# A change to a kernel

A Trainium2 kernel in raw Bass. Each change is traced through the code before it is run; then its result is given, and at the end why.

## The inputs

From the reference program:

~~~python
D_MODEL = 1024
BATCH = 1
SEQ = 512
DEPTH = 2
N_MIXERS = 2
N_A_LAYERS = (DEPTH + 1) // 2
N_B_LAYERS = DEPTH // 2
RMS_EPS = 1e-6
LRU_WIDTH = D_MODEL
LRU_HEADS = 4
LRU_BLOCK = LRU_WIDTH // LRU_HEADS
CONV_WIDTH = 4
LRU_C = 8.0
RWKV_HEAD = 64
RWKV_HEADS = D_MODEL // RWKV_HEAD
DECAY_LORA = 64
AAA_LORA = 64
GATE_LORA = 128
RWKV_GN_EPS = 64e-5
MEM_LEN = 256
MEM_HEADS = 4
MEM_HEAD_DIM = D_MODEL // MEM_HEADS
D_FF = 4 * D_MODEL
DEPTH_2 = 1
N_MEM = 256
EPS = 1e-6
HEAD_DIM = 64
DIL_PATTERNS = ((128, 1), (512, 4), (2048, 16))
N_GROUPS = len(DIL_PATTERNS)
ATTN_SLOTS = 4
ATTN_HEADS = N_GROUPS * ATTN_SLOTS
ATTN_WIDTH = ATTN_HEADS * HEAD_DIM
ATTN_OUT = ATTN_SLOTS * HEAD_DIM
ROT_DIM = HEAD_DIM // 4
ROPE_THETA = 500000.0
CONV_WIDTH_2 = 768
CONV_K = 3
MEM_HEAD_DIM_2 = 128
MEM_WIDTH = MEM_HEADS * MEM_HEAD_DIM_2
N_BRANCH = 3
IN_COLS = sum(IN_SIZES)
IN_SPLITS = tuple(int(c) for c in np.cumsum(IN_SIZES)[:-1])
N_EXPERT_GROUPS = 4
EXPERTS_PER_GROUP = 8
def setup_inputs(seed=0):
    out = dict(first_inputs(seed))
    for name, value in second_inputs(seed + 1).items():
        if name != "x":
            out[name + "_2"] = value
    return out
def setup_inputs(seed=0):
    import zlib
    import numpy as np
    out = dict(_drawn_inputs(seed))
    spreads = {}
    factors = {'a_gate_b': 7.372,
     'b_w1': 8.0,
     'b_w2': 8.0,
     'b_gn_b': 8.0,
     'g_mem_2': 8.0,
     'g_qn_attn_2': 8.0,
     'g_kn_attn_2': 8.0,
     'g_qn_mem_2': 8.0,
     'g_kn_mem_2': 8.0,
     'b_router_group_2': 33.897,
     'b_router_expert_2': 42.78,
     'g_ffn_2': 5.077}
    for name, (base, spread) in spreads.items():
        noise = np.random.default_rng([zlib.crc32(name.encode()), seed]).standard_normal(out[name].shape)
        drawn = base * np.exp(spread * noise) if base else spread * noise
        out[name] = __import__('jax').numpy.asarray(drawn.astype(out[name].dtype))
    for name, factor in factors.items():
        out[name] = (out[name] * factor).astype(out[name].dtype)
    return out
~~~

## The kernel

This version passes the check below. Parts that the changes do not touch are left out, as marked.

~~~python
from contextlib import ExitStack
import numpy as np
import concourse.bass as bass
from concourse import mybir
F32 = mybir.dt.float32
I32 = mybir.dt.int32
F32R = mybir.dt.float32r
U32 = mybir.dt.uint32
ALU = mybir.AluOpType
ACT = mybir.ActivationFunctionType
AX_X = mybir.AxisListType.X
P = 128
D = 1024
T = 512
DT = D // P
TT = T // P
# ... lines 17 to 26 left out
DECAY = float(np.exp(np.float32(-0.5)))
# ... lines 28 to 30 left out
EF = 512
CAP = 64
# ... lines 33 to 39 stand in the diff
    cols, at = {}, 0
    for name, n in [
# ... lines 42 to 49 left out
PCOL, NPAR = param_columns()
def const_columns():
    cols, width = {}, {}
    for region, name, n in [
        ("all", "ident", 128), ("all", "ones", 128), ("all", "blk", 128),
        ("B", "reset", 512), ("B", "gmask", 512),
# ... lines 56 to 62 stand in the diff
    return cols, width
CCOL, CWIDTH = const_columns()
def constants():
    c = {r: np.zeros((P, w), np.float32) for r, w in CWIDTH.items()}
    def put(name, a):
        region, at, n = CCOL[name]
        c[region][:, at:at + n] = a
    i = np.arange(P)
    put("ident", np.eye(P))
    put("ones", 1.0)
    put("blk", (i[:, None] // HD == i[None] // HD))
    put("reset", (np.arange(T) % CH != 0)[None].repeat(P, 0))
# ... lines 75 to 85 left out
    inv = np.float32(500000.0) ** (-np.arange(0, 16, 2, dtype=np.float32) / np.float32(16))
    put("inv", np.where(d < 16, inv[d % 8], 0.0)[:, None])
    put("ropeon", (d < 16)[:, None])
    put("ropeoff", (d >= 16)[:, None])
    put("tri", i[:, None] < i[None])
    same_class = i[None] - i[:, None]
    put("m1", np.concatenate([np.where(np.abs(4 * same_class + c) <= 64, 0.0, -BIG)
                              for c in range(-3, 4)], 1))
    put("m23", np.concatenate([np.where(np.abs(same_class) <= 64, 0.0, -BIG),
                               np.where(same_class % 4 == 0, 0.0, -BIG)], 1))
    put("tie", (64.0 - np.arange(32))[None].repeat(P, 0))
    put("extra", np.arange(NX)[None].repeat(P, 0))
    put("first", (CAP * np.arange(32))[None].repeat(P, 0))
# ... lines 99 to 104 stand in the diff
                 after=None, split=False):
        self.split = split
        self.name, self.src, self.cols, self.kind, self.evac = name, src, cols, kind, evac
# ... lines 108 to 112 left out
        self.after = after
# ... lines 114 to 123 left out
SHARED = {
# ... lines 125 to 143 left out
                        "sine_ready"],
    "heads_products": ["key_summed", "head_summed", "rotated", "scale_spread"],
# ... lines 146 to 160 stand in the diff
def program(nc, a, out, phases, known):
    ctx = ExitStack()
    with ctx:
# ... lines 164 to 170 left out
        def mark(name, key, by=1):
            s = sem(name)
            given[GROUP.get(name, name)] += by
            assert (name, key) not in marked, (name, key)
            marked[name, key] = given[GROUP.get(name, name)]
            return s, by
        def at(name, key):
            if known is None:
                return sem(name), 1
            v = known[name, key]
            return at(*v) if isinstance(v, tuple) else (sem(name), v)
        def sb(name, shape, dt=F32):
            return ctx.enter_context(nc.sbuf_tensor(name, shape, dt))
# ... lines 184 to 189 left out
        X = sb("X", [P, DT, T])
# ... lines 191 to 200 left out
        SC, SCP = both("SC", [P, 6, T])
        SQ = SC[:, 0:2, :]
        TMP = SC[:, 2:4, :]
        RS = SC[:, 4, :]
        LW = SC[:, 5, :]
        LB = sb("LB", [P, 2, T])
        comp = sb("comp", [P, 56])
        Pc = sb("Pc", [P, 8, T // CH])
        small = sb("small", [P, 256])
        eps_sb = sb("eps_sb", [P, 8])
        BK = ctx.enter_context(nc.psum_tensor("product_banks", [P, 4, T], F32))
        banks = [BK[:, i, :] for i in range(4)]
# ... lines 213 to 221 stand in the diff
        flat = Wr.rearrange("p r n -> p (r n)")
        def tile(n, k=None):
            return A[:, n, :] if k is None else A[:, n:n + k, :]
        def pc(name, j=0, n=1):
            first, _ = PCOL[name]
            return par[:, first + j:first + j + n]
        def cc(name, a0=0, n=None):
            r, first, m = CCOL[name]
            return con[r][:, first + a0:first + a0 + (m if n is None else n)]
# ... lines 231 to 247 left out
        def memory_plan(i, tag, after=None):
# ... lines 249 to 309 left out
        for tag in ("a0", "a1_"):
            if tag + "q" in by_name:
                q0 = tile0[tag + "q"]
                late, first = tiles[q0 + 7], tiles[q0 + 8:q0 + 10]
# ... lines 314 to 357 left out
        for name, free in (("w_o", ("rb_kept", (TT - 1, 7))), ("cx", ("masked", (NU_ - 1, 1)))):
            if name in split0:
                first = next(s for s in range(split0[name], len(split_uses)) if parts_slot[s] == 2)
# ... lines 361 to 372 left out
        def weights_high(act, upto):
            for s in range(highs[0], min(upto + 1, len(split_uses))):
                g = split_from[s][0]
                act.wait_ge(*at(f"weights_in_slot{g % RING}", g))
# ... lines 377 to 408 left out
        def load_weights(sp, names=None):
            g = 0
            for L in plan:
                for n, c in enumerate(L.chunks):
                    if g >= RING:
                        sp.wait_ge(*at(*chunk_uses[g - RING]))
                    if L.after:
                        sp.wait_ge(*at(*L.after))
# ... lines 417 to 419 left out
                    sp.dma_start(dst, src).then_inc(*mark(f"weights_in_slot{g % RING}", g, 16))
# ... lines 421 to 429 left out
        def slot_of(pe, name, n, kk, ww):
            g = chunk0[name] + n
            pe.wait_ge(*at(f"weights_in_slot{g % RING}", g))
# ... lines 433 to 526 left out
        def await_product(eng, name, t):
            eng.wait_ge(*at("products_done", (name, t)))
# ... lines 529 to 574 left out
        def norm_sum(pe, n, first=0, last=DT - 1, width=T):
# ... lines 576 to 676 left out
        def link(dve, ins):
            chain[0] += 1
            ins.then_inc(sem("vector_step"), 1)
            dve.wait_ge(sem("vector_step"), chain[0])
# ... lines 681 to 691 left out
        def lru_act(act):
# ... lines 693 to 725 left out
            for j in range(8):
# ... lines 727 to 732 left out
                nc.scalar.activation(tile(24 + j), tile(24 + j), ACT.Exp,
                                     scale=small[:, 16 + j:17 + j]).then_inc(
# ... lines 735 to 746 left out
            for j in range(8):
                ps = take_product(act, "w_out", j, ahead=(j < 7))
                branch_square(act, "l0o", j, ps[:, :], bias=pc("b_out", j))
                nc.scalar.activation(tile(24 + j), ps[:, :], ACT.Identity, scale=gain(0, 1)(j),
                                     bias=small[:, 24 + j:25 + j]).then_inc(
# ... lines 752 to 842 left out
        def value_rows(tag, m, c0, n):
            first = 12 if tag == "c" else 52
# ... lines 845 to 899 left out
        def softmax_act(act, tag, h, scale):
# ... lines 901 to 903 left out
            for q in range(TT):
                nc.scalar.activation(probs(h)[:, q, :], scores[:, q, :], ACT.Exp,
                                     bias=small[:, 32 + 4 * (h % 2) + q:33 + 4 * (h % 2) + q],
                                     scale=scale,
                                     accum_out=small[:, 40 + 4 * (h % 2) + q:41 + 4 * (h % 2) + q]).then_inc(
# ... lines 909 to 979 left out
        def softmax_max_dve(dve, tag, h, scale):
            m0 = 32 + 4 * (h % 2)
# ... lines 982 to 1103 left out
        def own_max_dve(dve, h):
            m0 = 32 + 4 * (h % 2)
# ... lines 1106 to 1110 left out
        def own_exp_act(act, h):
# ... lines 1112 to 1114 left out
            for q in range(TT):
                nc.scalar.activation(probs(h)[:, q, :], scores[:, q, :], ACT.Exp,
                                     bias=small[:, 32 + 4 * (h % 2) + q:33 + 4 * (h % 2) + q],
                                     scale=query_scale(h, q),
                                     accum_out=small[:, 40 + 4 * (h % 2) + q:41 + 4 * (h % 2) + q]).then_inc(
# ... lines 1120 to 1198 left out
        def rope_pe(pe, n):
# ... lines 1200 to 1208 left out
            pe.matmul((B6, B7)[n % 2][:, :], cc("rot"), tile(i), start=True, stop=True).then_inc(
# ... lines 1210 to 1285 left out
        def dil_mask_dve(dve, i):
# ... lines 1287 to 1291 left out
            for g, (a0, w, mask) in enumerate(((0, T, cc("m1", (3 - n) * P, T)),
                                               (T, 2 * P, cc("m23")))):
                nc.vector.tensor_tensor_reduce(
                    out=unit_scores(i)[:, a0:a0 + w], in0=score_banks(i)[:, a0:a0 + w], in1=mask,
                    scale=1.0, scalar=-3e38, op0=ALU.add, op1=ALU.max,
                    accum_out=small[:, c0 + g:c0 + g + 1]).then_inc(*mark("masked", (i, g)))
# ... lines 1298 to 1314 left out
        def dil_exp_act(act, i):
            c0 = 64 + 8 * (i % 3)
            act.wait_ge(*at("dil_max_ready", i))
            nc.scalar.activation(unit_scores(i), unit_scores(i), ACT.Exp,
                                 bias=small[:, c0 + 4:c0 + 5], scale=0.125,
                                 accum_out=small[:, c0 + 5:c0 + 6]).then_inc(
# ... lines 1321 to 1428 left out
        def second_dve(dve):
            if "B" not in phases:
                memory_norm(dve, "c")
            nc.vector.memset(small[:, 254:255], 0.0).then_inc(*mark("residual_free", 0))
# ... lines 1433 to 1476 left out
            for b in range(3):
                for j in range(8):
                    dve.wait_ge(*at("products_read_by_act", (f"gate{b}", j)))
# ... lines 1480 to 1500 left out
        lbf = LB.rearrange("p a t -> p (a t)")
        tmf = TMP.rearrange("p a t -> p (a t)")
# ... lines 1503 to 1522 left out
        HR = flat[:, 0:4096].rearrange("p (m n) -> p m n", m=TT)
        XR = H.rearrange("p a t -> p (a t)")[:, 0:4096].rearrange("p (m n) -> p m n", m=TT)
        XS = [flat[:, 4096 + 1024 * s:5120 + 1024 * s] for s in range(2)]
# ... lines 1526 to 1528 left out
        YR = [flat[:, 2048 + 1024 * s:3072 + 1024 * s] for s in range(2)]
        def onehot_dve(dve, shifted, n, dst):
            v = TIEV[:, :, 0:n]
            link(dve, nc.vector.tensor_scalar(v, shifted, 0.0, None, ALU.is_equal))
            link(dve, nc.vector.tensor_tensor(
                v, v, cc("tie", 0, n)[:, None, :].broadcast_to([P, 4, n]), ALU.mult))
            link(dve, nc.vector.tensor_reduce(TIEM, v, AX_X, ALU.max))
            link(dve, nc.vector.tensor_tensor(dst, v, TIEM[:, :, None].broadcast_to([P, 4, n]),
                                              ALU.is_equal))
# ... lines 1538 to 1544 stand in the diff
        def gained_act(act, t):
            act.wait_ge(*at("products_read_by_dve", ("wout2", t)))
            nc.scalar.activation(hn(t), X[:, t, :], ACT.Copy, scale=pc("g_ffn", t)).then_inc(
                *mark("gained_ready", t))
            if 3 <= t < DT - 1:
                act.wait_ge(*at("squares_added", ("h2", t - 2)))
            nc.scalar.activation(square_of_row(t), X[:, t, :], ACT.Square).then_inc(
                *mark("squares_ready", ("h2", t)))
        def row_squares_dve(dve, t):
            dve.wait_ge(*at("squares_ready", ("h2", t)))
            if t > 1:
                dve.wait_ge(*at("squares_added", ("h2", t - 1)))
            nc.vector.tensor_tensor(LW, square_of_row(t), LW, ALU.add).then_inc(
                *mark("squares_added", ("h2", t)))
# ... lines 1559 to 1571 left out
        def route_dve(dve):
# ... lines 1573 to 1615 left out
            link(dve, nc.vector.tensor_reduce(NB, TMPB.rearrange("p c n -> p n c"), AX_X, ALU.add))
            link(dve, nc.vector.tensor_tensor_scan(BEND, ones[:, 0:32], NB, 0.0, ALU.mult, ALU.add))
            link(dve, nc.vector.tensor_tensor(BST, BEND, NB, ALU.subtract))
            link(dve, nc.vector.tensor_tensor(JUMP, BST, cc("beyond"), ALU.add))
            ranks = S2[:, 1, 0:128].rearrange("p (m n) -> p m n", m=4)
            link(dve, nc.vector.tensor_scalar(OVER, ranks, float(CAP), float(CAP), ALU.is_ge,
                                              ALU.mult))
            link(dve, nc.vector.tensor_tensor(
                OVER, OVER, JUMP[:, None, :].broadcast_to([P, 4, 32]), ALU.mult))
            link(dve, nc.vector.tensor_tensor(
                DEST, ranks, cc("first")[:, None, :].broadcast_to([P, 4, 32]), ALU.add))
            link(dve, nc.vector.tensor_tensor(DEST, DEST, OVER, ALU.add))
# ... lines 1628 to 1635 stand in the diff
            link(dve, ins)
            for m in range(TT):
                ins = nc.vector.scalar_tensor_tensor(
                    out=FIRST[:, m, :], in0=cc("place"), scalar=DSUMS[1][:, m:m + 1],
                    in1=FIRST[:, m, :], op0=ALU.is_equal, op1=ALU.add)
            ins.then_inc(*mark("first_places_ready", 0))
            link(dve, nc.vector.tensor_tensor(
                CMP, BEND[:, None, :].broadcast_to([P, NX, NE]),
                cc("extra")[:, :, None].broadcast_to([P, NX, NE]), ALU.is_le))
            link(dve, nc.vector.tensor_reduce(BF_, CMP, AX_X, ALU.add))
            link(dve, nc.vector.tensor_scalar(BF_, BF_, float(P), cc("row"), ALU.mult, ALU.add))
            nc.vector.tensor_copy(wrow[:, 0:NX], BF_).then_inc(*mark("extras_known", 0))
            dve.wait_ge(*at("margin_exp_ready", 0))
            link(dve, nc.vector.tensor_reduce(SMG, EXG, AX_X, ALU.add))
            link(dve, nc.vector.tensor_scalar(wts[:, 0:4], EX, 1.0, None, ALU.add))
# ... lines 1651 to 1656 stand in the diff
                                 bias=eps_col(EPS)).then_inc(*mark("row_root_ready", 0))
            def rows(key, dst, **kw):
                for m in range(TT):
                    for g in range(2):
                        act.wait_ge(*at("turned", (key, m, g)))
                        nc.scalar.activation(dst[:, m, g * 512:(g + 1) * 512],
                                             (B6, B7)[g][:, :], ACT.Copy,
                                             **{n: v(m) for n, v in kw.items()}).then_inc(
                            *mark("rows_ready", (key, m, g)))
            act.wait_ge(*at("row_scale_ready", 0))
            rows("h2", HR, scale=lambda m: RSC[:, m:m + 1])
# ... lines 1668 to 1681 left out
        def route_pe(pe):
            pe.wait_ge(*at("squares_added", ("h2", DT - 2)))
            row_sums_pe(pe, LW, False)
            router_pe(pe, DT - 1)
            pe.wait_ge(*at("squares_ready", ("h2", DT - 1)))
# ... lines 1687 to 1689 left out
            for m in range(TT):
                for k in range(m + 1):
                    pe.matmul(S2[:, 1, 32 * m:32 * m + 32], ones if k < m else cc("tri"),
# ... lines 1693 to 1696 left out
            turn_rows_pe(pe, xt, "xr", lambda m, g: [("rows_ready", ("xr", m - 1, g) if m else
                                                      ("h2", 3, g))])
        def first_rows_pe(pe):
            pe.wait_ge(*at("first_places_ready", 0))
            pe.wait_ge(*at("rows_ready", ("xr", TT - 1, 1)))
            for k in range(8):
                for m in range(TT):
                    mm = pe.matmul((B6, B7)[k // 4][:, (k % 4) * P:(k % 4 + 1) * P],
# ... lines 1705 to 1727 stand in the diff
        STAGES = [("gate", 0), ("up", 0)]
        for b in range(1, len(PAIRS)):
            STAGES += [("gate", b), ("up", b), ("down", b - 1)]
        STAGES += [("down", len(PAIRS) - 1)]
        LOADS = [(kind, b, h) for kind, b in STAGES for h in range(halves(b))]
        LOAD_AT = {key: g for g, key in enumerate(LOADS)}
        def unit_slot(key):
            place = (2, 3, 4, 5, 6, 0, 1, 7)[LOAD_AT[key] % RINGW]
            return X[:, :, :] if place == 7 else A[:, 8 * place:8 * place + 8, :]
        def unit_rows(key):
            v = unit_slot(key)
            return v.rearrange("p (k a) t -> p k (a t)", k=4) if key[0] == "down" else v
        def unit_ready(pe, key):
            who = "extra" if PAIRS[key[1]][0] == "extra" else "unit"
            pe.wait_ge(*at(f"{who}_loaded{LOAD_AT[key] % RINGW}", key))
# ... lines 1743 to 1746 left out
        def slot_free(eng, key):
            g = LOAD_AT[key]
            if g >= RINGW:
                kind, b, _ = LOADS[g - RINGW]
                eng.wait_ge(*at("unit_used", (kind, b)))
            elif "C" in phases:
                eng.wait_ge(*at(*SLOT_FREE[g]))
        EXPERT_W = {"gate": a.w_gate_2[0], "up": a.w_up_2[0], "down": a.w_down_2[0]}
        def load_main(sp, key):
            kind, b, h = key
            slot_free(sp, key)
            e = 2 * PAIRS[b][1] + h
            src = EXPERT_W[kind][e].rearrange("(p k) n -> p k n", p=P)
            sp.dma_start(unit_rows(key), src).then_inc(
                *mark(f"unit_loaded{LOAD_AT[key] % RINGW}", key, 16))
        def load_extra(pool, key):
            kind, b, h = key
            slot_free(pool, key)
            x = 2 * PAIRS[b][1] + h
            src = EXPERT_W[kind].rearrange("e (p k) n -> (e p) (k n)", p=P)
            pool.indirect_dma_start(
                out=unit_slot(key).rearrange("p k t -> p (k t)"), out_offset=None, in_=src,
# ... lines 1769 to 1793 stand in the diff
            for g in range(2):
                for i in range(4):
                    mm = pe.transpose((B6, B7)[g][:, i * P:(i + 1) * P],
                                      XS[b % 2][:, 4 * g + i:D:DT], ident)
            mm.then_inc(*mark("pair_rows_turned", b))
        def pair_product_pe(pe, kind, b):
            for h in range(halves(b)):
                unit_ready(pe, (kind, b, h))
            for k in range(8):
                for h in range(halves(b)):
                    r = slice(CAP * h, CAP * h + CAP)
                    mm = pe.matmul(BK[r, 0 if kind == "gate" else 1, :],
                                   XT[b % 2][:, k * P + CAP * h:k * P + CAP * h + CAP],
                                   unit_rows((kind, b, h))[:, k, :], start=(k == 0),
                                   stop=(k == 7))
            mm.then_inc(*mark("unit_used", (kind, b)))
        def pair_gate_pe(pe, b):
# ... lines 1811 to 1813 left out
            else:
                pe.wait_ge(*at("rows_known", 0))
# ... lines 1816 to 1827 left out
        def pair_down_pe(pe, b):
# ... lines 1829 to 1831 left out
            if b:
                pe.wait_ge(*at("pair_output_ready", (b - 1, 1)))
# ... lines 1834 to 1841 left out
            mm.then_inc(*mark("unit_used", ("down", b)))
        def experts_pe(pe):
            last = len(PAIRS) - 1
            first_rows_pe(pe)
            for b in range(len(PAIRS)):
# ... lines 1847 to 1849 left out
                if b < last:
# ... lines 1851 to 1854 left out
            hidden_turn_pe(pe, last)
            pair_down_pe(pe, last)
        def pair_rows_act(act, b):
            act.wait_ge(*at("pair_rows_turned", b))
            if b >= 2:
                act.wait_ge(*at("unit_used", ("up", b - 2)))
# ... lines 1861 to 1874 stand in the diff
            act.wait_ge(*at("hidden_turned", b))
            if b >= 2:
                act.wait_ge(*at("unit_used", ("down", b - 2)))
            nc.scalar.activation(HT[b % 2], S2[:, 0, :], ACT.Copy).then_inc(
                *mark("hidden_turned_ready", b))
        def pair_out_act(act, b):
            act.wait_ge(*at("unit_used", ("down", b)))
            if b >= 2:
                act.wait_ge(*at(f"pair_stored{b % 2}", b - 2))
# ... lines 1884 to 1892 stand in the diff
            for b in range(len(PAIRS)):
                pair_silu_act(act, b)
                if b:
                    hidden_turn_act(act, b - 1)
                if b < last:
# ... lines 1898 to 1900 left out
            hidden_turn_act(act, last)
            pair_out_act(act, last)
        def experts_dve(dve):
            for b in range(len(PAIRS)):
                dve.wait_ge(*at("silu_ready", b))
                dve.wait_ge(*at("unit_used", ("up", b)))
                nc.vector.tensor_tensor(HROW[b % 2], BK[:, 1, :], HROW[b % 2], ALU.mult).then_inc(
# ... lines 1908 to 1929 stand in the diff
                        in1=XR[:, m, :], op0=ALU.mult, op1=ALU.add)
                    if k == 0:
                        link(dve, ins)
                    else:
                        ins.then_inc(*mark("token_done", m))
        def store_sp(sp):
            for m in range(TT):
                sp.wait_ge(*at("token_done", m))
                sp.dma_start(out[m * P:(m + 1) * P, :], XR[:, m, :]).then_inc(
                    *mark(f"output_stored{m}", 0, 16))
            for m in range(TT):
                sp.wait_ge(*at(f"output_stored{m}", 0))
        def memory_ahead(tag):
            return tag == "m1" and "C" in phases
        def mlp_act(act, i, tag, prev):
            early_parts_act(act, tag + "n", gain(i, 4), x_ready(prev), arena(40))
            for h in range(2):
                up = f"{tag}up{h}"
                def rectified(j):
                    z = tile(40 + j % 4)
                    act.wait_ge(*at("products_read_by_dve", (up, j)))
                    alink(act, nc.scalar.activation(z, z, ACT.Square))
                    high_part(act, (up, j), high(j), z, [])
                for j in range(16):
                    take_product(act, up, j)
                    if h == 0 and j == SIDE - 1:
                        norm_root(act, tag + "n")
                        for t in range(SIDE - 1):
# ... lines 1958 to 1965 stand in the diff
                    norm_root(act, "cm", width=M)
                if h == 0:
# ... lines 1968 to 1991 left out
        def mlp_dve(dve, i, tag):
            norm_rstd(dve, tag + "n")
            for h in range(2):
                up, down = f"{tag}up{h}", f"{tag}down{h}"
                for j in range(17):
                    if j < 16:
                        ps = await_product(dve, up, j)
# ... lines 1999 to 2046 left out
        def mix_act(act, m):
            i, name = MIX[m]
            for t in range(8):
# ... lines 2050 to 2053 left out
                nc.scalar.activation(mixbuf(m, t), hn(t), ACT.Copy,
                                     scale=comp[:, i * 8 + t:i * 8 + t + 1]).then_inc(
# ... lines 2056 to 2070 stand in the diff
                kw = {} if bias is None else {"bias": pc(bias, j)}
                nc.scalar.activation(dst(j), ps[0:rows, :], func, **kw).then_inc(
                    *mark("products_read_by_act", (name, j)))
        def rwkv_act(act, prev):
# ... lines 2075 to 2081 stand in the diff
            mix_act(act, 2)
            take(act, "w1", lambda j: LW[0:64, :], ACT.Tanh, n=1, rows=64)
# ... lines 2084 to 2088 left out
            take(act, "a1", lambda j: LB[0:64, 0, :], ACT.Copy, n=1, rows=64)
            mix_act(act, 5)
            take(act, "a2", arena(32), ACT.Sigmoid, "a0")
            take(act, "g1", lambda j: LB[:, 1, :], ACT.Sigmoid, n=1)
# ... lines 2093 to 2111 left out
            for j in range(8):
# ... lines 2113 to 2123 left out
                nc.scalar.activation(Pc[:, j, :], tile(40 + j)[:, CH - 1:T:CH], ACT.Copy).then_inc(
# ... lines 2125 to 2408 left out
        def chunk_dve(dve, tl, c):
# ... lines 2410 to 2419 left out
            for g in range(2):
# ... lines 2421 to 2426 left out
                nc.vector.tensor_tensor(new, new, Pc[:, 4 * g:4 * g + 4, n:n + 1]
                                        .broadcast_to([P, 4, HD]), ALU.mult).then_inc(
# ... lines 2429 to 2440 left out
        def rwkv_pe(pe):
# ... lines 2442 to 2448 left out
            for m, (i, name) in enumerate(MIX):
# ... lines 2450 to 2453 left out
                first = {"r": "r", "w": "w1", "k": "k_", "a": "a1", "v": "v_", "g": "g1"}[name]
# ... lines 2455 to 2472 left out
            for tl in range(TT):
                rows_pe(pe, tl)
                pe.wait_ge(*at("rows_ready", (tl, 2, 1)))
# ... lines 2476 to 2487 left out
        def rows_pe(pe, tl):
            for n, src in enumerate((AT_, BT_, KT_)):
                for g in range(2):
                    if n:
                        pe.wait_ge(*at("rows_ready", (tl, n - 1, g)))
                    elif tl == 0:
                        pe.wait_ge(*at("rows_ready", ("v", TT - 1, g)))
# ... lines 2495 to 2498 left out
        def turn_pe(pe, src, ready, _, key):
            for m in range(TT):
                for g in range(2):
                    for r in ready(g):
                        pe.wait_ge(*at(*r))
                    if m:
                        pe.wait_ge(*at("rows_ready", (key, m - 1, g)))
# ... lines 2506 to 2509 left out
        def rwkv_dve(dve):
# ... lines 2511 to 2514 left out
            nc.vector.memset(small[:, 255:256], 0.0).then_inc(*mark("complements_ready", 0))
# ... lines 2516 to 2685 left out
        def _(sp):
            for i in range(4):
                sp.dma_start(X[:, 2 * i:2 * i + 2, :], a.xT[:, 2 * i:2 * i + 2, :]).then_inc(
                    *mark(f"loaded_x{i}", 0, 16))
# ... lines 2690 to 2695 stand in the diff
            pool.dma_start(par[:, :], a.par).then_inc(*mark("loaded_par", 0, 16))
            pool.dma_start(con["all"][:, :], a.conall).then_inc(*mark("loaded_conall", 0, 16))
# ... lines 2698 to 2725 left out
            if "C" in phases:
# ... lines 2727 to 2733 left out
                pool.dma_start(tile(20).bitcast(I32), pos).then_inc(
# ... lines 2735 to 2739 left out
                pool.dma_start(BR[:, 0:4], a.b_router_group_2.broadcast_to([P, 4])).then_inc(
                    *mark("loaded_router_bias", 0, 16))
                pool.dma_start(BR[:, 4:36], a.b_router_expert_2.broadcast_to([P, 32])).then_inc(
                    *mark("loaded_router_bias2", 0, 16))
                for n in ("cq", "qa", "ka", "cx", "cc", "cb", "gate0", "gate1", "gate2", "wout2"):
                    split_weights(pool, n)
            if "D" in phases:
                third_uses = [s for s in range(len(split_uses)) if parts_slot[s] == 2]
# ... lines 2748 to 2761 stand in the diff
                lru_act(act)
                attend_act(act, 0, "a0", "l0o", 1.0 / 16, 4, 2, None, None, None)
                mlp_act(act, 0, "m0", "a0x")
# ... lines 2765 to 2773 left out
            if phases[-1] == "C":
                act.wait_ge(*at("products_read_by_dve", ("wout2", 7)))
                act.dma_start(out, X[:, :, :]).then_inc(*mark("output_stored", 0, 16))
                act.wait_ge(*at("output_stored", 0))
            elif phases[-1] != "D":
                act.wait_ge(*at("residual_ready", ({"A": "m0x", "B": "m1x"}[phases[-1]], 7)))
                act.dma_start(out, X[:, :, :]).then_inc(*mark("output_stored", 0, 16))
                act.wait_ge(*at("output_stored", 0))
# ... lines 2782 to 2798 left out
        def _(dve):
            if "D" in phases:
                nc.vector.memset(LB[:, :, :], 0.0).then_inc(*mark("zeros_set", 0))
# ... lines 2802 to 2849 left out
def kernel(**inputs):
# ... lines 2851 to 2854 left out
    def build(known):
        nc = bacc.Bacc("TRN2", target_bir_lowering=False, num_devices=1)
        a = SimpleNamespace(**{n: nc.dram_tensor(f"in_{n}", v.shape, mybir.dt.from_np(v.dtype),
                                                 kind="ExternalInput").ap()
# ... lines 2859 to 2865 left out
    got = r.results[0]["out_dram"]
# ... lines 2867 to 2869 left out
~~~

## The check

Each version is built for the chip and then run in the instruction-level simulator with its race detector on. The run must end, and the outputs must be finite and agree with the reference within bounds. A version can fail by a data race, a semaphore race, a deadlock, NaN or inf, wrong values, a read of memory that it has not written, or a refusal by the build. The simulator fills memory that was never written with NaN and refuses most reads of bytes that still belong to an earlier tile.

## Change 1, to the kernel above

~~~diff
--- before.py
+++ after.py
@@ -33,7 +33,8 @@
 NX = 2 * T // (CAP + 1)
 NPAIR = NE // 2
 XPAIR = (NX + 1) // 2
-NROW = (NPAIR + XPAIR) * P
+NCOL = NPAIR + XPAIR
+NO_ROW = 65536.0
 UNIT = 8 * T
 RINGW = 8
 def param_columns():
@@ -56,7 +57,7 @@
         ("C", "rot", 128), ("C", "inv", 1), ("C", "ropeon", 1), ("C", "ropeoff", 1),
         ("C", "m1", 896), ("C", "m23", 256),
         ("D", "tri", 128), ("D", "tie", 32), ("D", "extra", NX), ("D", "first", 32),
-        ("D", "beyond", 32), ("D", "row", 1), ("D", "place", 128),
+        ("D", "beyond", 32), ("D", "row", 1), ("D", "place", 128), ("D", "token", 8),
     ]:
         cols[name] = (region, width.get(region, 0), n)
         width[region] = width.get(region, 0) + n
@@ -99,6 +100,7 @@
     put("beyond", (NE - 1.0 - np.arange(32))[None].repeat(P, 0))
     put("row", i[:, None])
     put("place", i[None].repeat(P, 0))
+    put("token", i[:, None] + P * np.arange(8)[None] - NO_ROW)
     return c
 class Lin:
     def __init__(self, name, src, cols, k=D, kind="chan", evac="act", w=None, rows=TT,
@@ -146,15 +148,16 @@
     "branches_by_act": ["branch_scaled", "projected"],
     "routing_by_vector": ["row_scale_ready", "group_shifted", "margin_ready", "choices_ready",
                           "extras_known", "rows_known", "first_places_ready", "hidden_ready",
-                          "token_done"],
+                          "row_ids_ready", "token_done"],
     "routing_by_scalar": ["gained_ready", "row_root_ready", "group_exp_ready", "margin_exp_ready"],
     "routing_sums": ["router_done", "row_squares_summed"],
     "routing_products": ["ranks_done"],
     "experts_by_scalar": ["pair_rows_ready", "silu_ready", "hidden_turned_ready",
                           "pair_output_ready"],
     "experts_products": ["pair_rows_turned", "hidden_turned"],
-    **{f"tokens_moved{j}": [f"scattered{j}", f"gathered{j}"] for j in range(8)},
-    **{f"sync_moved{j}": [f"weights_in_slot{j}", f"output_stored{j}"] for j in range(TT)},
+    **{f"tokens_moved{j}": [f"id_scattered{j}", f"outputs_loaded{j}"] for j in range(8)},
+    **{f"sync_moved{j}": [f"weights_in_slot{j}", f"h2_stored{j}", f"output_stored{j}"]
+       for j in range(TT)},
     "parts_by_vector": ["part_source_ready", "low_part_ready"],
 }
 GROUP = {kind: group for group, kinds in SHARED.items() for kind in kinds}
@@ -213,9 +216,13 @@
         wts = sb("wts", [P, 8])
         rows_of = sb("rows_of", [P, 8], I32)
         wrow = sb("wrow", [P, 16], I32)
+        row_ids = sb("row_ids", [P, NCOL])
+        from_row = sb("from_row", [P, NCOL], I32)
+        to_row = sb("to_row", [P, NCOL], I32)
         if "D" in phases:
-            xs_dram = nc.dram_tensor("expert_rows", (NROW, D), F32, kind="Internal").ap()
-            ys_dram = nc.dram_tensor("expert_outputs", (NROW, D), F32, kind="Internal").ap()
+            h2_dram = nc.dram_tensor("token_rows", (T, D), F32, kind="Internal").ap()
+            id_dram = nc.dram_tensor("row_ids_table", (P * NCOL, 1), F32, kind="Internal").ap()
+            ys_dram = nc.dram_tensor("expert_outputs", (2 * T, D), F32, kind="Internal").ap()
         S2 = ctx.enter_context(nc.psum_tensor("score_banks", [P, 2, T], F32))
         B6 = ctx.enter_context(nc.psum_tensor("turn_bank", [P, T], F32))
         B7 = ctx.enter_context(nc.psum_tensor("stat_bank", [P, T], F32))
@@ -1538,7 +1545,11 @@
         def wide(v, n):
             return v[:, :, None].broadcast_to([P, 4, n])
         RSC = small[:, 240:244]
-        DSUMS = [lbf[:, 1000:1004], lbf[:, 1004 + NX:1008 + NX]]
+        DS = tmf[:, 992:1000]
+        DSUMS = [DS[:, 4 * k:4 * k + 4] for k in range(2)]
+        COLUMN, PLACE = tmf[:, 1000:1008], tmf[:, 1008:1016]
+        STEPS = tmf[:, 0:8 * (NCOL - 1)].rearrange("p (j c) -> p j c", j=8)
+        SROW, GROW = tmf[:, 192:192 + NCOL], tmf[:, 224:224 + NCOL]
         FIRST = SQ[:, 0, :].rearrange("p (m r) -> p m r", m=TT)
         def square_of_row(t):
             return LW if t == 0 else SQ[:, 1, :] if t == DT - 1 else (B6, B7)[t % 2][:, :]
@@ -1628,8 +1639,15 @@
             for k in range(2):
                 link(dve, nc.vector.tensor_tensor(oe[k], oe[k], DEST, ALU.mult))
                 link(dve, nc.vector.tensor_reduce(DSUMS[k], oe[k], AX_X, ALU.add))
-                link(dve, nc.vector.tensor_copy(rows_of[:, 4 * k:4 * k + 4], DSUMS[k]))
-            nc.vector.memset(small[:, 253:254], 0.0).then_inc(*mark("rows_known", 0))
+            link(dve, nc.vector.tensor_scalar(PLACE, DS, CAP / P, None, ALU.mult))
+            link(dve, nc.vector.tensor_tensor(
+                STEPS, PLACE[:, :, None].broadcast_to([P, 8, NCOL - 1]),
+                cc("first")[:, None, 1:NCOL].broadcast_to([P, 8, NCOL - 1]), ALU.is_ge))
+            link(dve, nc.vector.tensor_reduce(COLUMN, STEPS, AX_X, ALU.add))
+            link(dve, nc.vector.tensor_scalar(COLUMN, COLUMN, 1.0 - P * NCOL, None, ALU.mult))
+            link(dve, nc.vector.scalar_tensor_tensor(out=COLUMN, in0=DS, scalar=float(NCOL),
+                                                     in1=COLUMN, op0=ALU.mult, op1=ALU.add))
+            nc.vector.tensor_copy(rows_of[:, :], COLUMN).then_inc(*mark("rows_known", 0))
             for m in range(TT):
                 ins = nc.vector.tensor_scalar(FIRST[:, m, :], cc("place"), DSUMS[0][:, m:m + 1], None,
                                               ALU.is_equal)
@@ -1651,6 +1669,12 @@
             link(dve, nc.vector.tensor_tensor(wts[:, 0:4], wts[:, 0:4], SMG, ALU.mult))
             link(dve, nc.vector.reciprocal(wts[:, 0:4], wts[:, 0:4]))
             link(dve, nc.vector.tensor_tensor(wts[:, 4:8], wts[:, 0:4], EX, ALU.mult))
+            dve.wait_ge(*at("row_ids_loaded", 0))
+            link(dve, nc.vector.tensor_scalar(SROW, row_ids[:, :], NO_ROW, None, ALU.add))
+            link(dve, nc.vector.tensor_scalar(GROW, SROW, float(T), float(-T), ALU.is_ge, ALU.mult))
+            link(dve, nc.vector.tensor_tensor(GROW, GROW, SROW, ALU.add))
+            nc.vector.tensor_copy(to_row[:, :], SROW)
+            nc.vector.tensor_copy(from_row[:, :], GROW).then_inc(*mark("row_ids_ready", 0))
         def route_act(act):
             act.wait_ge(*at("row_squares_summed", 0))
             nc.scalar.activation(RSC, S2[:, 1, 256:260], ACT.Sqrt, scale=1.0 / D,
@@ -1705,23 +1729,21 @@
                                    HR[:, m, k:D:DT], FIRST[:, m, :], start=(m == 0),
                                    stop=(m == TT - 1))
             mm.then_inc(*mark("pair_rows_turned", 0))
-        def scatter_pool(pool):
+        def ids_pool(pool):
             pool.wait_ge(*at("rows_known", 0))
-            pool.wait_ge(*at("rows_ready", ("h2", 3, 1)))
-            pool.wait_ge(*at("scratch_cleared", PIECES - 1))
-            for k in range(2):
-                for m in range(TT):
-                    j = 4 * k + m
-                    pool.indirect_dma_start(
-                    out=xs_dram, out_offset=bass.IndirectOffsetOnAxis(
+            pool.wait_ge(*at("ids_cleared", 0))
+            for j in range(8):
+                pool.indirect_dma_start(
+                    out=id_dram, out_offset=bass.IndirectOffsetOnAxis(
                         ap=rows_of[:, j:j + 1].bitcast(U32), axis=0),
-                    in_=HR[:, m, :], in_offset=None).then_inc(*mark(f"scattered{j}", 0, 16))
+                    in_=cc("token", j, 1), in_offset=None).then_inc(
+                        *mark(f"id_scattered{j}", 0, 16))
         PAIRS = []
         for i in range(0, NPAIR, 2):
             PAIRS += [("main", i), ("extra", i // 2), ("main", i + 1)]
-        def first_row(b):
+        def column(b):
             kind, i = PAIRS[b]
-            return (i if kind == "main" else NPAIR + i) * P
+            return i if kind == "main" else NPAIR + i
         def halves(b):
             kind, i = PAIRS[b]
             return 1 if kind == "extra" and 2 * i + 1 >= NX else 2
@@ -1769,25 +1791,60 @@
                 in_offset=bass.IndirectOffsetOnAxis(ap=wrow[:, x:x + 1].bitcast(U32), axis=0),
                 bounds_check=NE * P - 1, oob_is_err=False).then_inc(
                 *mark(f"extra_loaded{LOAD_AT[key] % RINGW}", key, 16))
-        def load_rows(eng, b):
-            eng.dma_start(XS[b % 2], xs_dram[first_row(b):first_row(b) + P, :]).then_inc(
-                *mark(f"pair_rows_loaded{b % 2}", b, 16))
+        def rows_in_pool(pool, b):
+            c = column(b)
+            pool.indirect_dma_start(
+                out=XS[b % 2], out_offset=None, in_=h2_dram,
+                in_offset=bass.IndirectOffsetOnAxis(ap=from_row[:, c:c + 1].bitcast(U32), axis=0),
+                bounds_check=T - 1, oob_is_err=False).then_inc(
+                    *mark(f"pair_rows_loaded{b % 2}", b, 16))
+        def rows_out_pool(pool, b):
+            c = column(b)
+            pool.wait_ge(*at("pair_output_ready", (b, 1)))
+            pool.indirect_dma_start(
+                out=ys_dram,
+                out_offset=bass.IndirectOffsetOnAxis(ap=to_row[:, c:c + 1].bitcast(U32), axis=0),
+                in_=YR[b % 2], in_offset=None, bounds_check=2 * T - 1, oob_is_err=False).then_inc(
+                    *mark(f"pair_stored{b % 2}", b, 16))
         def experts_sp(sp):
             early = [key for key in LOADS[:RINGW] if PAIRS[key[1]][0] == "main"]
             for key in early:
                 load_main(sp, key)
-            for j in range(8):
-                sp.wait_ge(*at(f"scattered{j}", 0))
-            load_rows(sp, 1)
-            load_rows(sp, 2)
+            for m in range(TT):
+                sp.wait_ge(*at("rows_ready", ("h2", m, 1)))
+                sp.dma_start(h2_dram[m * P:(m + 1) * P, :], HR[:, m, :]).then_inc(
+                    *mark(f"h2_stored{m}", 0, 16))
+            for j in range(8):
+                sp.wait_ge(*at(f"id_scattered{j}", 0))
+            sp.dma_start(row_ids[:, :], id_dram.rearrange("(p c) a -> p (c a)", p=P)).then_inc(
+                *mark("row_ids_loaded", 0, 16))
             for key in LOADS:
                 if PAIRS[key[1]][0] == "main" and key not in early:
                     load_main(sp, key)
-        def extras_pool(pool):
+        def experts_pool(pool):
+            last = len(PAIRS) - 1
+            def extras_in(*stages):
+                for key in LOADS:
+                    g = LOAD_AT[key]
+                    place = LOADS[g - RINGW][0:2] if g >= RINGW else None
+                    if PAIRS[key[1]][0] == "extra" and place in stages:
+                        load_extra(pool, key)
             pool.wait_ge(*at("extras_known", 0))
-            for key in LOADS:
-                if PAIRS[key[1]][0] == "extra":
-                    load_extra(pool, key)
+            extras_in(None)
+            pool.wait_ge(*at("row_ids_ready", 0))
+            for m in range(TT):
+                pool.wait_ge(*at(f"h2_stored{m}", 0))
+            rows_in_pool(pool, 1)
+            rows_in_pool(pool, 2)
+            for b in range(len(PAIRS)):
+                extras_in(("gate", b))
+                if b + 3 <= last:
+                    pool.wait_ge(*at("pair_rows_turned", b + 1))
+                    rows_in_pool(pool, b + 3)
+                extras_in(("up", b), ("down", b - 1))
+                if b:
+                    rows_out_pool(pool, b - 1)
+            rows_out_pool(pool, last)
         def pair_turn_pe(pe, b):
             pe.wait_ge(*at(f"pair_rows_loaded{b % 2}", b))
             pe.wait_ge(*at("pair_rows_ready", (b - 1, 1)))
@@ -1861,14 +1918,12 @@
             for g in range(2):
                 nc.scalar.activation(XT[b % 2][:, g * T:(g + 1) * T], (B6, B7)[g][:, :],
                                      ACT.Copy).then_inc(*mark("pair_rows_ready", (b, g)))
-            if 0 < b < len(PAIRS) - 2:
-                load_rows(act, b + 2)
         def pair_silu_act(act, b):
             act.wait_ge(*at("unit_used", ("gate", b)))
             if b >= 2:
                 act.wait_ge(*at("hidden_turned", b - 2))
-            for j in range(8) if b == 0 else ():
-                act.wait_ge(*at(f"scattered{j}", 0))
+            for m in range(TT) if b == 0 else ():
+                act.wait_ge(*at(f"h2_stored{m}", 0))
             nc.scalar.activation(HROW[b % 2][:, :], BK[:, 0, :], ACT.Silu).then_inc(
                 *mark("silu_ready", b))
         def hidden_turn_act(act, b):
@@ -1884,9 +1939,6 @@
             for n in range(2):
                 nc.scalar.activation(YR[b % 2][:, n * T:(n + 1) * T], BK[:, 2 + n, :],
                                      ACT.Copy).then_inc(*mark("pair_output_ready", (b, n)))
-            act.wait_ge(*at("pair_output_ready", (b, 1)))
-            act.dma_start(ys_dram[first_row(b):first_row(b) + P, :], YR[b % 2]).then_inc(
-                *mark(f"pair_stored{b % 2}", b, 16))
         def experts_act(act):
             last = len(PAIRS) - 1
             pair_rows_act(act, 0)
@@ -1908,22 +1960,19 @@
                     *mark("hidden_ready", b))
         def got(k, m):
             return A[:, 8 * k:8 * k + 8, :].rearrange("p (m a) t -> p m (a t)", m=TT)[:, m, :]
-        def gather_pool(pool):
-            pool.wait_ge(*at("unit_used", ("down", len(PAIRS) - 1)))
+        def outputs_sp(sp):
+            sp.wait_ge(*at("unit_used", ("down", len(PAIRS) - 1)))
             for b in (len(PAIRS) - 2, len(PAIRS) - 1):
-                pool.wait_ge(*at(f"pair_stored{b % 2}", b))
+                sp.wait_ge(*at(f"pair_stored{b % 2}", b))
             for m in range(TT):
                 for k in range(2):
                     j = 4 * k + m
-                    pool.indirect_dma_start(
-                    out=got(k, m), out_offset=None, in_=ys_dram,
-                    in_offset=bass.IndirectOffsetOnAxis(ap=rows_of[:, j:j + 1].bitcast(U32),
-                                                        axis=0)).then_inc(
-                        *mark(f"gathered{j}", 0, 16))
+                    sp.dma_start(got(k, m), ys_dram[j * P:(j + 1) * P, :]).then_inc(
+                        *mark(f"outputs_loaded{j}", 0, 16))
         def combine_dve(dve):
             for m in range(TT):
                 for k in range(2):
-                    dve.wait_ge(*at(f"gathered{4 * k + m}", 0))
+                    dve.wait_ge(*at(f"outputs_loaded{4 * k + m}", 0))
                     dve.wait_ge(*at("rows_ready", ("xr", 3, 1)))
                     ins = nc.vector.scalar_tensor_tensor(
                         out=XR[:, m, :], in0=got(k, m), scalar=wts[:, 4 * k + m:4 * k + m + 1],
@@ -1958,8 +2007,8 @@
                             rectified(t)
                     if h or j >= SIDE - 1:
                         rectified(j)
-                    if tag == "m0" and "D" in phases and j % 2 and 8 * h + j // 2 < PIECES:
-                        clear_scratch(act, 8 * h + j // 2)
+                    if tag == "m0" and "D" in phases and h == 0 and j == 1:
+                        clear_ids(act)
                     if h and j >= 8 and memory_ahead(tag):
                         norm_square(act, "cm", j - 8, memory("c", j - 8), [("loaded_c", 0)], M)
                 if h and memory_ahead(tag):
@@ -2056,15 +2105,10 @@
                     *mark("mix_started", (m, t)))
             if m in MIX_PARTS:
                 mix_parts_act(act, m)
-        PIECES = 12
-        def clear_scratch(act, piece):
-            n = NROW // P // PIECES
+        def clear_ids(act):
             act.wait_ge(*at("zeros_set", 0))
-            act.dma_start(xs_dram[piece * n * P:(piece + 1) * n * P, :]
-                          .rearrange("(b p) n -> p b n", p=P),
-                          LB.rearrange("p a t -> p (a t)")[:, None, :]
-                          .broadcast_to([P, n, D])).then_inc(
-                *mark("scratch_cleared", piece, 16))
+            act.dma_start(id_dram.rearrange("(p c) a -> p (c a)", p=P), LB[:, 0, 0:NCOL]).then_inc(
+                *mark("ids_cleared", 0, 16))
         def take(act, name, dst, func, bias=None, n=8, rows=P):
             for j in range(n):
                 ps = take_product(act, name, j)
@@ -2075,7 +2119,7 @@
             norm_squares(act, "l1n", xt, x_ready(prev))
             first_highs(act, "r")
             if "D" in phases:
-                act.wait_ge(*at("scratch_cleared", PIECES - 1))
+                act.wait_ge(*at("ids_cleared", 0))
             mix_act(act, 0)
             mix_act(act, 1)
             take(act, "r", arena(0), ACT.Copy)
@@ -2690,6 +2734,7 @@
             load_weights(sp)
             if "D" in phases:
                 experts_sp(sp)
+                outputs_sp(sp)
                 store_sp(sp)
         @block.gpsimd
         def _(pool):
@@ -2748,14 +2793,12 @@
                 pool.wait_ge(*at("products_done", split_uses[third_uses[-1]]))
                 pool.dma_start(shared[:, 0:CWIDTH["D"]], a.conD).then_inc(
                     *mark("loaded_conD", 0, 16))
-                scatter_pool(pool)
-                extras_pool(pool)
-                gather_pool(pool)
+                ids_pool(pool)
+                experts_pool(pool)
         @block.scalar
         def _(act):
             if "D" in phases and "A" not in phases:
-                for piece in range(PIECES):
-                    clear_scratch(act, piece)
+                clear_ids(act)
             act.wait_ge(*at("constants_set", 0))
             act.wait_ge(*at("loaded_par", 0))
             if "A" in phases:
~~~

### Trace

1. The diff in order.
 - Constants: `NROW` becomes `NCOL`, `NO_ROW` is added, and a "token" column of 8 joins region D.
 - SHARED: `row_ids_ready` joins the vector group. `tokens_moved{j}` now holds `id_scattered{j}` and `outputs_loaded{j}`. `sync_moved{j}` gains `h2_stored{j}`.
 - Memory: `row_ids`, `from_row` and `to_row` are new in SBUF. `h2_dram` and `id_dram` are new, `ys_dram` is [1024, D], and `xs_dram` goes.
 - route_dve: `DSUMS` moves to `tmf`; a table index goes to `rows_of`; SROW and GROW go to `to_row` and `from_row`.
 - Pool: `ids_pool`, `rows_in_pool`, `rows_out_pool` and `experts_pool`.
 - SP: stores h2 rows, loads `row_ids`, then runs `outputs_sp`.
 - ACT: drops its row loads and stores, waits on `h2_stored`, and clears ids once from LB.

2. Index arithmetic. NX = 1024 // 65 = 15, so XPAIR = 8 and NCOL = 16 + 8 = 24; `id_dram` has 3072 entries. PLACE = DS × 0.5 is compared with `first[1:24]` = 64..1472, so COLUMN counts the c with DS ≥ 128c. The result is 24·DS − 3071·c. DS = 0 gives 0; DS = 300 gives c = 2 and 7200 − 6142 = 1058 = 44·24 + 2; DS = 3071 gives c = 23 and 73704 − 70633 = 3071. The load with "(p c)" returns place 44, column 2 for row 300. Correct and in bounds.

3. Id values. Token column j holds p + 128j − 65536, and a cleared entry holds 0. SROW is then 0..1023 or 65536. GROW subtracts 512 at or above 512, giving 0..511 or 65024. The bounds 511 and 1023 with `oob_is_err=False` skip the empty rows. All values are exact in fp32, and every `ys_dram` row 128j + p has one writer, so the plain load of rows `j*P:(j+1)*P` meets the right token and weight. Values hold.

4. Could `tmf` regions collide? STEPS is 0:184, SROW 192:216, GROW 224:248, DS 992:1000, COLUMN 1000:1008, PLACE 1008:1016. They are disjoint among themselves. The other views of `tmf` are in left-out lines, so nothing more can be settled here.

5. DVE dependencies. Each dependent operation before `rows_of` is linked. `to_row`'s copy carries no increment, but `from_row`'s copy behind it does; the Trainium skill's PSUM page gives VectorE as a strict FIFO queue, and the FIRST loop likewise signals by its last operation. Both copies read SROW or GROW after links. Ordered.

6. HR reuse. YR[0] is `flat[:, 2048:3072]`, which is HR for m = 2. ACT waits for all four `h2_stored` in silu 0 before it writes HROW or YR. This replaces the old wait on `scattered`. Closed.

7. XS rows that a gather skips keep their old bytes. A garbage row only feeds its own output row, and the out-of-bounds scatter drops it. Whether every byte of 4096:6144 was written depends on lines that are left out.

8. LB clear. `clear_ids` runs at h = 0, j = 1, where piece 0 used to be, and mixing waits for `ids_cleared`. The source LB is still the zeros behind `zeros_set`. Scatters wait for `ids_cleared`. Closed.

9. Semaphore values must be run by hand, since names in one group share a count: `given[GROUP.get(name, name)] += by` and `marked[name, key] = given[...]`. The value recorded is the running total in the order in which the Python code calls `mark`, not the order of execution. Before the change, `scattered{j}` and `gathered{j}` were both marked in the gpsimd block, scatter first, so 16 and then 32 matched the run.

10. After the change, who marks `tokens_moved0`? `outputs_sp` sits in the sync block, after `experts_sp(sp)`. `ids_pool` sits in the block under `@block.gpsimd`, which the source places after the sync block. Traced in that order, `mark("outputs_loaded0", 0, 16)` brings the group from 0 to 16 and records 16. Then `mark("id_scattered0", 0, 16)` brings it to 32 and records 32. The same holds for j = 1 to 7.

11. Does `at` undo this? With `known` given it returns `sem(name), v`, v being the recorded number. The first build returns 1 only as a placeholder. The printed lines contain no reordering; the lines inside `kernel` that carry `known` over are left out.

12. The run: Pool passes `rows_known` and `ids_cleared` and issues eight scatters; each shared semaphore reaches 16. SP, after the h2 stores, executes `sp.wait_ge(*at("id_scattered0", 0))`, which asks for 32. The only other increments are those of `outputs_loaded0`, and SP issues them in `outputs_sp`, behind this wait. The count stays 16.

13. What follows: `row_ids_loaded` never arrives, so DVE stops in route_dve and Pool stops at `row_ids_ready`. PE and ACT stop for want of pair rows.

14. Is the same true of `sync_moved{j}`? Weights, h2 stores and output stores are all marked and issued by SP, in that order, so trace order equals run order. `row_ids_ready` is DVE's like the rest of its group, marked before `hidden_ready`. These are consistent.

15. Pool against PE and ACT: at b = 0 Pool issues extras by stage, gathers pair 3 after `pair_rows_turned` 1, then at b = 1 stores pair 0. Pair 3's XS slot is released by that turn. PE needs pair 1 and 2 rows, both issued before the loop. No further cycle appears in the printed lines.

16. Weighing: the index arithmetic and buffer hand-overs hold where they are visible. The fault is the `tokens_moved{j}` group split between SP, traced first, and Pool, which runs first. It makes SP wait for 32 with only 16 obtainable, on every schedule. The wait cannot be met wrongly before it hangs, so a deadlock is the forecast; the remaining doubt is in the left-out semaphore and build lines.

Verdict before the run: it deadlocks (chance of passing: 13 in 100).

### Result

The version deadlocked.

~~~text
DeadlockException: Deadlock detected!
simulate(): machine quiescent with 14 timeline(s) still parked — deadlock:
  Core 0: SP waits for an instruction of its own.
  Core 0: SP is stuck at I-446 (EventSemaphore, just after kernel.py:1815): tokens_moved0 (Sem118) is 16 and must be >= 32. SP I-638 (DMACopy, kernel.py:1970) would add 16, but comes 98 instructions after this wait, on the same engine.
  Core 0: ACT is stuck at I-5223 (Activation, kernel.py:1919): experts_products (Sem159) is 1 and must be >= 2. P
~~~

## Trying a fix

Steps 9 to 12 found it: `tokens_moved0` stays at 16 against 32, and SP's I-638 would add the rest behind SP's own wait at I-446. One engine must mark scatters before loads; Pool issuing both does so without new semaphores. The message breaks off within ACT's entry.

~~~diff
--- before.py
+++ after.py
@@ -2735,5 +2735,4 @@
             if "D" in phases:
                 experts_sp(sp)
-                outputs_sp(sp)
                 store_sp(sp)
         @block.gpsimd
@@ -2796,4 +2795,5 @@
                 ids_pool(pool)
                 experts_pool(pool)
+                outputs_sp(pool)
         @block.scalar
         def _(act):
~~~

Pool now marks and issues `id_scattered{j}` at 16, then `outputs_loaded{j}` at 32. SP's waits come before `row_ids_loaded`, on which the expert rows and thus the output loads depend, so the later increments are ordered. The loads keep their waits, and SP goes straight to `store_sp`. What remains is anything the deadlock hid: NaN in skipped XS rows, or a collision of the new `tmf` views with left-out ones. Chance of passing: 76 in 100.

The patched version passed the check.

The pass confirms that issuing the loads from Pool ends the hang, and it showed no fault behind it; the patched version was not run on a chip. The patch cures the fault and gives up SP as the issuer of the output loads, so `outputs_sp` now runs on Pool. "One engine must mark scatters before loads" is too strict: two engines would do with separate semaphores.

## Why change 1 failed

The deciding rule is in the code: `mark` records a running total, so a wait counts every increment of its group marked up to its own name. Each of those must be able to run without that wait having passed, and each one marked later must be ordered after the wait or after those counted. Before the change one block, Pool's, both marked and issued the scatters and the gathers, which kept the two orders alike.

The mixed group also spoiled DVE's wait: the total recorded for `outputs_loaded{j}` could have been met by the scatter alone. The hang hid that.

A chip would hang too: by the code nothing else raises the semaphore, and the Trainium skill's hang guide lists unsatisfiable semaphore waits as a cause.

The trace in hindsight. Steps 10 and 12 decided it, and both hold.

Step 14 relied in part on left-out lines for the order of the DVE calls. Step 11 rested on the unseen carrying of `known`; the message settles it. Steps 4 and 7 left open the other `tmf` views and whether the XS bytes were written. The patched version leaves those lines alone and passed, so neither failed the check; that holds for the simulator only.

To carry over. When a change adds or moves increments of a shared semaphore, take each wait and list the increments that its recorded count includes, which the order of tracing fixes. Then see whether any of them runs only behind that wait, and whether one marked later could arrive in place of one counted.
